# Layer 0 work order: final ada gate chunks moved up among the HGRN output-projection weights, and one fewer plain FFN column pair

A Trainium2 kernel in Tile, reviewed for correctness before it was run.

## The reference

~~~python
import jax
import jax.numpy as jnp
from jax import lax
import numpy as np
D_MODEL = 1024
BATCH = 1
SEQ = 512
DEPTH = 2
N_MIXERS = 2
N_A_LAYERS = (DEPTH + 1) // 2
N_B_LAYERS = DEPTH // 2
HG_EXPAND = 128
HG_HEADS = D_MODEL // HG_EXPAND
HG_KDIM = HG_EXPAND
HG_VDIM = D_MODEL // HG_HEADS
HG_CHUNK = 32
ATT_HEAD_DIM = 128
ATT_HEADS = D_MODEL // ATT_HEAD_DIM
DILATED_GROUPS = ((128, 1), (512, 4), (2048, 16))
N_GROUPS = len(DILATED_GROUPS)
ATT_QKV_COLS = N_GROUPS * 3 * ATT_HEADS * ATT_HEAD_DIM
ROPE_THETA = 500000.0
ROPE_DIM = ATT_HEAD_DIM // 4
D_FF = -(-(8 * D_MODEL) // (3 * 256)) * 256
NORM_EPS = 1e-6
kernel_name = 'hybrid_hgrn2_dilated_attn_block'
def rms_norm(x, g):
    xf = x.astype(jnp.float32)
    y = xf * lax.rsqrt(jnp.mean(xf * xf, axis=-1, keepdims=True) + NORM_EPS)
    return (y * g.astype(jnp.float32)).astype(x.dtype)
def apply_partial_rope(t, cos, sin):
    half = ROPE_DIM // 2
    t1 = t[..., :half]
    t2 = t[..., half:ROPE_DIM]
    return jnp.concatenate([t1 * cos - t2 * sin, t2 * cos + t1 * sin, t[..., ROPE_DIM:]], axis=-1)
def hgrn2_mixer(u, w_in, lb, norm_g, w_out):
    B, S, _ = u.shape
    H, K, C = HG_HEADS, HG_KDIM, HG_CHUNK
    proj = (u @ w_in).astype(jnp.float32).reshape(B, S, 4, H, K)
    q_raw, f_raw, v, g = proj[:, :, 0], proj[:, :, 1], proj[:, :, 2], proj[:, :, 3]
    lb = lb.astype(jnp.float32).reshape(H, K)
    log_f = jnp.log(lb + (1.0 - lb) * jax.nn.sigmoid(f_raw))
    k = (1.0 - lb) * jax.nn.sigmoid(-f_raw)
    q = jax.nn.silu(q_raw)
    NC = S // C
    rs = lambda t: t.reshape(B, NC, C, H, t.shape[-1])
    q, k, v, log_f = rs(q), rs(k), rs(v), rs(log_f)
    b = jnp.cumsum(log_f, axis=2)
    q_dec = q * jnp.exp(b)
    k_inv = k * jnp.exp(-b)
    causal = jnp.tril(jnp.ones((C, C), dtype=bool))
    a = jnp.einsum('bnchk,bnshk->bnhcs', q_dec, k_inv)
    a = jnp.where(causal, a, 0.0)
    o_intra = jnp.einsum('bnhcs,bnshv->bnchv', a, v)
    b_last = b[:, :, -1:]
    k_end = k * jnp.exp(b_last - b)
    chunk_decay = jnp.exp(b_last[:, :, 0])
    def step(state, xs):
        q_c, k_c, v_c, dec = xs
        o_c = jnp.einsum('bchk,bhkv->bchv', q_c, state)
        state = dec[..., None] * state + jnp.einsum('bchk,bchv->bhkv', k_c, v_c)
        return state, o_c
    xs = (jnp.moveaxis(q_dec, 1, 0), jnp.moveaxis(k_end, 1, 0),
          jnp.moveaxis(v, 1, 0), jnp.moveaxis(chunk_decay, 1, 0))
    state0 = jnp.zeros((B, H, K, HG_VDIM), jnp.float32)
    _, o_inter = lax.scan(step, state0, xs)
    o = (o_intra + jnp.moveaxis(o_inter, 0, 1)).reshape(B, S, H, HG_VDIM)
    o = o * lax.rsqrt(jnp.mean(o * o, axis=-1, keepdims=True) + NORM_EPS)
    o = o * norm_g.astype(jnp.float32).reshape(H, HG_VDIM)
    o = o.reshape(B, S, D_MODEL) * jax.nn.silu(g.reshape(B, S, D_MODEL))
    return o.astype(u.dtype) @ w_out
def dilated_group_attention(q, k, v, window, dilation):
    B, S, H, Dh = q.shape
    L = S // dilation
    n_win = window // dilation
    blk = n_win
    nb = -(-L // blk)
    Lp = nb * blk
    def gather(t):
        t = t.reshape(B, L, dilation, H, Dh).transpose(0, 2, 1, 3, 4).reshape(B * dilation, L, H, Dh)
        t = jnp.pad(t, ((0, 0), (0, Lp - L), (0, 0), (0, 0)))
        return t.reshape(B * dilation, nb, blk, H, Dh)
    def with_prev(t):
        prev = jnp.pad(t, ((0, 0), (1, 0), (0, 0), (0, 0), (0, 0)))[:, :-1]
        return jnp.concatenate([prev, t], axis=2)
    qb = gather(q)
    kw = with_prev(gather(k))
    vw = with_prev(gather(v))
    s = jnp.einsum('bnqhd,bnkhd->bnhqk', qb, kw)
    qi = jnp.arange(blk)[:, None]
    ki = jnp.arange(2 * blk)[None, :]
    dist = blk + qi - ki
    band = (dist >= 0) & (dist <= n_win)
    has_prev = (jnp.arange(nb)[:, None, None] > 0) | (ki >= blk)[None]
    valid = band[None] & has_prev
    s = jnp.where(valid[None, :, None], s, -jnp.inf)
    m = jnp.max(s, axis=-1, keepdims=True)
    p = jnp.exp(s - m)
    z = jnp.sum(p, axis=-1, keepdims=True)
    o = jnp.einsum('bnhqk,bnkhd->bnqhd', p, vw) / jnp.swapaxes(z, 2, 3)
    lse = jnp.swapaxes((m + jnp.log(z))[..., 0], 2, 3)
    def scatter_back(t):
        rest = t.shape[3:]
        t = t.reshape(B, dilation, Lp, *rest)[:, :, :L]
        return jnp.moveaxis(t, 1, 2).reshape(B, S, *rest)
    return scatter_back(o), scatter_back(lse)
def dilated_attention_mixer(u, cos, sin, w_in, w_out):
    B, S, _ = u.shape
    proj = (u @ w_in).astype(jnp.float32).reshape(B, S, N_GROUPS, 3, ATT_HEADS, ATT_HEAD_DIM)
    scale = ATT_HEAD_DIM ** -0.5
    outs = []
    lses = []
    for gi, (window, dilation) in enumerate(DILATED_GROUPS):
        q = apply_partial_rope(proj[:, :, gi, 0], cos, sin) * scale
        k = apply_partial_rope(proj[:, :, gi, 1], cos, sin)
        v = proj[:, :, gi, 2]
        o_g, lse_g = dilated_group_attention(q, k, v, window, dilation)
        outs.append(o_g)
        lses.append(lse_g)
    wts = jax.nn.softmax(jnp.stack(lses, axis=0), axis=0)
    o = jnp.einsum('gbsh,gbshd->bshd', wts, jnp.stack(outs, axis=0))
    return o.reshape(B, S, D_MODEL).astype(u.dtype) @ w_out
def swiglu_ffn(u, w_in, w_out):
    gate, up = jnp.split(u @ w_in, 2, axis=-1)
    return (jax.nn.silu(gate) * up) @ w_out
def setup_inputs(seed: int = 0) -> dict:
    key = jax.random.key(seed)
    ks = jax.random.split(key, 16)
    D = D_MODEL
    nrm = jax.random.normal
    x = nrm(ks[0], (BATCH, SEQ, D), jnp.float32)
    c = nrm(ks[1], (BATCH, D), jnp.float32)
    offset = jax.random.randint(ks[2], (BATCH, 1), 0, 1024, dtype=jnp.int32)
    positions = offset + jnp.arange(SEQ, dtype=jnp.int32)[None, :]
    ada_w = nrm(ks[3], (DEPTH, D, 6 * D), jnp.float32) * (0.5 * D ** -0.5)
    ada_b = nrm(ks[4], (DEPTH, 6 * D), jnp.float32) * 0.02
    norm_g = 1.0 + 0.05 * nrm(ks[5], (DEPTH, 4, D), jnp.float32)
    hgrn_w_in = nrm(ks[6], (N_A_LAYERS, D, 4 * D), jnp.float32) * D ** -0.5
    hgrn_lower_bounds = 1.0 + 0.5 * nrm(ks[7], (N_A_LAYERS, D), jnp.float32)
    hgrn_norm_g = 1.0 + 0.05 * nrm(ks[8], (N_A_LAYERS, D), jnp.float32)
    hgrn_w_out = nrm(ks[9], (N_A_LAYERS, D, D), jnp.float32) * D ** -0.5
    attn_w_in = nrm(ks[10], (N_B_LAYERS, D, ATT_QKV_COLS), jnp.float32) * D ** -0.5
    attn_w_out = nrm(ks[11], (N_B_LAYERS, D, D), jnp.float32) * D ** -0.5
    ffn_w_in = nrm(ks[12], (DEPTH, D, 2 * D_FF), jnp.float32) * D ** -0.5
    ffn_w_out = nrm(ks[13], (DEPTH, D_FF, D), jnp.float32) * D_FF ** -0.5
    return {'x': x, 'c': c, 'positions': positions, 'ada_w': ada_w, 'ada_b': ada_b,
            'norm_g': norm_g, 'hgrn_w_in': hgrn_w_in, 'hgrn_lower_bounds': hgrn_lower_bounds,
            'hgrn_norm_g': hgrn_norm_g, 'hgrn_w_out': hgrn_w_out, 'attn_w_in': attn_w_in,
            'attn_w_out': attn_w_out, 'ffn_w_in': ffn_w_in, 'ffn_w_out': ffn_w_out}
def reference(x, c, positions, ada_w, ada_b, norm_g, hgrn_w_in, hgrn_lower_bounds,
              hgrn_norm_g, hgrn_w_out, attn_w_in, attn_w_out, ffn_w_in, ffn_w_out):
    cond = jax.nn.silu(c)
    inv_freq = ROPE_THETA ** (-jnp.arange(0, ROPE_DIM, 2, dtype=jnp.float32) / ROPE_DIM)
    ang = positions.astype(jnp.float32)[..., None] * inv_freq
    cos = jnp.cos(ang)[:, :, None, :]
    sin = jnp.sin(ang)[:, :, None, :]
    lbs = jnp.cumsum(jax.nn.softmax(hgrn_lower_bounds.astype(jnp.float32), axis=0), axis=0)
    lbs = lbs - lbs[0:1]
    h = x
    for layer in range(DEPTH):
        mod = (cond @ ada_w[layer] + ada_b[layer])[:, None, :]
        sh1, sc1, g1, sh2, sc2, g2 = jnp.split(mod, 6, axis=-1)
        u = rms_norm(h, norm_g[layer, 0]) * (1.0 + sc1) + sh1
        idx = layer // N_MIXERS
        if layer % N_MIXERS == 0:
            y = hgrn2_mixer(u, hgrn_w_in[idx], lbs[idx], hgrn_norm_g[idx], hgrn_w_out[idx])
        else:
            y = dilated_attention_mixer(u, cos, sin, attn_w_in[idx], attn_w_out[idx])
        h = h + (1.0 + g1) * rms_norm(y, norm_g[layer, 1])
        u = rms_norm(h, norm_g[layer, 2]) * (1.0 + sc2) + sh2
        y = swiglu_ffn(u, ffn_w_in[layer], ffn_w_out[layer])
        h = h + (1.0 + g2) * rms_norm(y, norm_g[layer, 3])
    return h
_drawn_inputs = setup_inputs
def setup_inputs(seed=0):
    import zlib
    import numpy as np
    out = dict(_drawn_inputs(seed))
    spreads = {}
    factors = {}
    for name, (base, spread) in spreads.items():
        noise = np.random.default_rng([zlib.crc32(name.encode()), seed]).standard_normal(out[name].shape)
        drawn = base * np.exp(spread * noise) if base else spread * noise
        out[name] = jnp.asarray(drawn.astype(out[name].dtype))
    for name, factor in factors.items():
        out[name] = (out[name] * factor).astype(out[name].dtype)
    return out
~~~

## The kernel before

This version passed the check below.

Parts that the change does not touch are left out, as marked.

~~~python
from contextlib import ExitStack
import numpy as np
import concourse.bass as bass
import concourse.tile as tile
from concourse import mybir
from concourse.masks import make_identity
F32 = mybir.dt.float32
F32R = mybir.dt.float32r
I32 = mybir.dt.int32
AF = mybir.ActivationFunctionType
OP = mybir.AluOpType
P = 128
S = 512
D = 1024
KT = D // P
NT = S // P
DFF = 2816
NF = DFF // P
NH = 8
EPS = 1e-6
NEG = -1e30
ORDERED = {mybir.EngineType.PE, mybir.EngineType.Activation, mybir.EngineType.DVE, mybir.EngineType.Pool}
SCALE = 128 ** -0.5
TWO_PI = 2.0 * np.pi
# ... lines 25 to 27 left out
MAGIC = 12582912.0
R0 = 0
class Stream:
    def __init__(self, nc, pool, items, raws, parts):
        self.nc, self.pool, self.items, self.raws, self.parts = nc, pool, items, raws, parts
        self.loaded = 0
        self.done = 0
        self.raw = {}
        self.ready = []
        self.wpos = [i for i, it in enumerate(items) if it[0] == "w"]
        self.taken = 0
    def _load(self, i):
        kind, src = self.items[i][:2]
        if src is None:
            self.raw[i] = None
            return
        t = self.pool.tile([P, 2048], F32, name=f"raw{i}", tag="raw", bufs=self.raws)
# ... lines 45 to 58 left out
    def fill(self):
        real = lambda i: self.items[i][1] is not None
        while self.loaded < len(self.items) and sum(map(real, range(self.done, self.loaded))) + real(self.loaded) <= self.raws:
            self._load(self.loaded)
            self.loaded += 1
    def process_to(self, end):
        while self.done < end:
            self.fill()
            i = self.done
            kind = self.items[i][0]
            t = self.raw.pop(i)
            if kind == "w":
                hi = self.pool.tile([P, 2048], F32R, name=f"hi{i}", tag="hi", bufs=self.parts)
                lo = self.pool.tile([P, 2048], F32R, name=f"lo{i}", tag="lo", bufs=self.parts)
# ... lines 73 to 75 left out
            else:
                self.items[i][2](t)
            self.done += 1
        self.fill()
    def pieces(self, n, flat=False):
        i = self.done
        t = self.raw.pop(i)
        hi = self.pool.tile([P, 2048], F32R, name=f"hi{i}", tag="hi", bufs=self.parts)
        lo = self.pool.tile([P, 2048], F32R, name=f"lo{i}", tag="lo", bufs=self.parts)
        self.ready.append((hi, lo))
        self.done += 1
        rows = 1 if flat else KT
        size = 2048 // rows // n
        cut = lambda a, k: a.rearrange("p (k c) -> p k c", k=rows)[:, :, k * size:(k + 1) * size]
        def pair(k):
            return (lambda: self.nc.scalar.copy(cut(hi, k), cut(t, k)),
                    lambda: self.nc.vector.tensor_sub(cut(lo, k), cut(t, k), cut(hi, k).bitcast(F32)))
        return [pair(k) for k in range(n)]
    def quarters(self):
        assert self.items[self.done][0] == "quarters"
        self.fill()
        self.done += 1
        return self.raw.pop(self.done - 1)
    def part_tiles(self):
        self.count = getattr(self, "count", 0) + 1
        return [self.pool.tile([P, 2048], F32R, name=f"{tag}q{self.count}", tag=tag, bufs=self.parts) for tag in ("hi", "lo")]
    def take(self, ahead=None):
        ahead = self.parts - 1 if ahead is None else ahead
        k = min(self.taken + ahead, len(self.wpos) - 1)
        stop = next((i for i in range(self.done, len(self.items)) if self.items[i][0] == "quarters"), len(self.items))
        self.process_to(min(self.wpos[k] + 1, stop))
        if k == len(self.wpos) - 1:
            self.process_to(stop)
        self.taken += 1
        return self.ready.pop(0)
class Fillers:
    def __init__(self):
        self.at = {}
        self.n = 0
    def add(self, when, fn):
        self.at.setdefault(max(when, self.n), []).append(fn)
    def tick(self):
        for fn in self.at.pop(self.n, []):
            fn()
        self.n += 1
    def drain(self):
        while self.at:
            self.tick()
def block_kernel(tc, x, c, positions, ada_w, ada_b, norm_g, hgrn_w_in, lower, hgrn_norm_g, hgrn_w_out,
                 attn_w_in, attn_w_out, ffn_w_in, ffn_w_out, inv_freq, out):
    nc = tc.nc
    act, dve, pool, pe = nc.scalar, nc.vector, nc.gpsimd, nc.tensor
    x2, out2 = x[0], out[0]
    V4 = lambda t: t.rearrange("p (a b) -> p a b", a=4)
    with ExitStack() as ctx:
        base = ctx.enter_context(tc.tile_pool(name="base", bufs=1))
        wp = ctx.enter_context(tc.tile_pool(name="weights", bufs=1))
        psum = ctx.enter_context(tc.tile_pool(name="psum", bufs=1, space=bass.MemoryType.PSUM))
        dpool = ctx.enter_context(tc.tile_pool(name="scratch", bufs=1, space=bass.MemoryType.DRAM))
        uid = [0]
        def bank(tag):
            uid[0] += 1
            return psum.tile([P, 512], F32, name=f"ps_{tag}{uid[0]}", tag=tag, bufs={"mm": 4, "a": 2, "b": 2}[tag])
        def fresh(p, shape, tag, bufs=1, dt=F32):
            uid[0] += 1
            return p.tile(shape, dt, name=f"{tag}{uid[0]}", tag=tag, bufs=bufs)
        tcx = ctx.enter_context(ExitStack())
        cond_tiles = tcx.enter_context(tc.tile_pool(name="tiled", bufs=1, side="right")).tile([P, KT, 32], F32, name="cond_tiles")
        pre = ctx.enter_context(ExitStack())
        sp = pre.enter_context(tc.tile_pool(name="start", bufs=1, side="right"))
        rowsC = sp.tile([8, P], F32, name="rowsC")
        rowsA = sp.tile([96, P], F32, name="rowsA")
        rowsB = sp.tile([80, P], F32, name="rowsB")
        nc.sync.dma_start(rowsC, c.rearrange("o (k p) -> (o k) p", p=P))
        h = base.tile([P, NT, D], F32, name="h")
        ident = base.tile([P, P], F32, name="ident")
        make_identity(nc, ident)
        ones = base.tile([P, P], F32, name="ones")
        pool.memset(ones, 1.0)
        expo = base.tile([P, 4], F32, name="expo")
        pool.memset(expo, -0.5)
        smallB = base.tile([P, 80], F32, name="smallB")
        ngc = lambda l, v: smallB[:, (l * 4 + v) * 8:(l * 4 + v + 1) * 8]
        hng = smallB[:, 64:72]
        adab = base.tile([P, 96], F32, name="adab")
        abc = lambda l, v: adab[:, (l * 6 + v) * 8:(l * 6 + v + 1) * 8]
        cond = base.tile([P, 8], F32, name="cond")
        shared = base.tile([P, 4, S], F32, name="shared")
        cs = shared[:, 0:2]
        cols = base.tile([P, 8, 8], F32, name="cols")
        accs = {}
        gates = {}
        turns_of_acc = [0]
        def acc_place():
            turns_of_acc[0] += 1
            return shared[:, 2 + turns_of_acc[0] % 2]
        by_pe = lambda l, v: l == 0 and v in (2, 3, 4)
        def ada_groups(l, v, hf, kq):
            def run(raw):
                if kq == 0:
                    accs[l, v, hf] = bank("mm")
                ps, r = accs[l, v, hf], V4(raw)
                for k in range(4):
                    j = slice(32 * k, 32 * k + 32)
                    pe.matmul(ps[j], cond_tiles[:, kq * 4 + k], r[:, k], start=kq == 0, stop=kq == 1,
                              tile_position=(0, 32 * k))
                if kq == 1:
                    accs[l, v, hf] = acc_place()
                    act.copy(accs[l, v, hf], ps)
            return run
        def ada_chunk(l, v, hf, kq):
            if by_pe(l, v):
                return ada_groups(l, v, hf, kq)
            def run(raw):
                if kq == 0:
                    accs[l, v, hf] = acc_place()
                a = accs[l, v, hf]
                r = V4(raw)
                for k in range(4):
                    kt = kq * 4 + k
                    sc = cond[:, kt:kt + 1]
                    if kt == 0:
                        dve.tensor_scalar(a, r[:, k], sc, None, op0=OP.mult)
                    else:
                        dve.scalar_tensor_tensor(a, r[:, k], sc, a, op0=OP.mult, op1=OP.add)
                if kq == 1:
                    pool.partition_all_reduce(a, a, P, bass.bass_isa.ReduceOp.add)
            return run
        def ada_item(l, v, hf, kq):
            src = ada_w[l, kq * 512:(kq + 1) * 512, v * D + hf * 512:v * D + (hf + 1) * 512]
            return ("ada", src.rearrange("(k p) n -> p k n", p=P), ada_chunk(l, v, hf, kq))
        def to_col(dst, rows, k):
            jk = fresh(base, [P, P], "diag", 1)
            dve.tensor_tensor_reduce(jk, rows[:, k * P:(k + 1) * P], ident, 1.0, 0.0, OP.mult, OP.add, dst)
        def col_done(l, v, sl, src=None):
            dst = cols[:, l * 4 + v - (1 if v > 2 else 0), sl]
            dve.tensor_add(dst, dst if src is None else src, abc(l, v)[:, sl])
            if v in (1, 4):
                dve.scalar_tensor_tensor(dst, dst, 1.0, ngc(l, 0 if v == 1 else 2)[:, sl], op0=OP.add, op1=OP.mult)
        def col_fin(l, v, hf):
            def run(_=None):
                a = accs.pop((l, v, hf))
                if by_pe(l, v):
                    b = bank("b")
                    for k in range(4):
                        pe.matmul(b[:, k:k + 1], a[:, k * P:(k + 1) * P], ones[:, 0:1], start=True, stop=True)
                    col_done(l, v, slice(hf * 4, hf * 4 + 4), b[:, 0:4])
                    return
                for k in range(4):
                    c = l * 4 + v - (1 if v > 2 else 0)
                    to_col(cols[:, c, hf * 4 + k:hf * 4 + k + 1], a, k)
                col_done(l, v, slice(hf * 4, hf * 4 + 4))
            return run
        def row_fin(l, v, hf):
            def run(raw):
                if hf == 0:
                    gates[l, v] = fresh(base, [P, D], "gate", 1)
                g = gates[l, v][:, hf * 512:(hf + 1) * 512]
                a = accs.pop((l, v, hf))
                if by_pe(l, v):
                    b = bank("b")
                    pe.matmul(b, ones, a, start=True, stop=True)
                    a = b
                dve.tensor_add(g, a, raw[:, 0:512])
                dve.scalar_tensor_tensor(g, g, 1.0, raw[:, 512:D], op0=OP.add, op1=OP.mult)
            return run
        def fin_item(l, v, hf):
            if v not in (2, 5):
                return ("do", None, col_fin(l, v, hf))
            sl = slice(hf * 512, (hf + 1) * 512)
            b = ada_b[l:l + 1, v * D + hf * 512:v * D + (hf + 1) * 512].broadcast_to((P, 512))
            n = norm_g[l, v // 2 if v == 2 else 3:(2 if v == 2 else 4), sl].broadcast_to((P, 512))
            return ("rows", (b, n), row_fin(l, v, hf))
        def ada_seq(*vecs):
            res, last = [], None
            for l, v in vecs:
                for hf in range(2):
                    res.append([ada_item(l, v, hf, 0)])
                    res.append(([fin_item(*last)] if last else []) + [ada_item(l, v, hf, 1)])
                    last = (l, v, hf)
            return res + [[], [fin_item(*last)]]
        def win(w, c0, n=256):
            return ("w", w[:, c0:c0 + n].rearrange("(k p) n -> p k n", p=P))
        def wtok(w, kq, c0):
            return ("w", w[kq * 512:(kq + 1) * 512, c0:c0 + 512].rearrange("(k p) n -> p k n", p=P))
        def wrow(w, j):
            return ("w", w[j * 256:(j + 1) * 256, :].rearrange("(k p) n -> p k n", p=P))
        def weave(ws, others, first, every=1):
            res, o, n = [], list(others), 0
            for i, w in enumerate(ws):
                res.append(w)
                while i >= first + n * every and o:
                    res += o.pop(0)
                    n += 1
            return res + [i for g in o for i in g]
        items = []
        W = hgrn_w_in[0]
        hg = []
        for p in range(4):
            hg += [win(W, D + p * 256), win(W, p * 256)]
            if p:
                hg.append(win(W, 3 * D + (p - 1) * 256))
        hg.append(win(W, 3 * D + 3 * 256))
        hg_o = [wtok(hgrn_w_out[0], kq, hf * 512) for hf in range(2) for kq in range(2)]
        PLAIN = (3, 2)
        def ffn_ws(l):
            a, w = [], ffn_w_in[l]
            for j in range(PLAIN[l]):
                a += [win(w, j * 256), win(w, DFF + j * 256)]
            for f in range(2 * PLAIN[l], NF):
                a.append(("quarters", tuple(w[:, c:c + P].rearrange("(k p) n -> p k n", p=P) for c in (DFF + f * P, f * P))))
            return a, [wrow(ffn_w_out[l], j) for j in range(NF // 2)]
        items += weave(hg, ada_seq((0, 2), (0, 4), (0, 3)), 1)
        items += hg_o
        f0a, f0b = ffn_ws(0)
        n0 = 2 * PLAIN[0]
        items += weave(f0a[:n0], ada_seq((0, 5)), 2, 1) + f0a[n0:]
        items += weave(f0b[:9], ada_seq((1, 1), (1, 0)), 0, 0.9) + f0b[9:]
        AW = attn_w_in[0]
        def av(g, hf):
            return [wtok(AW, kq, (g * 3 + 2) * D + hf * 512) for kq in range(2)]
        def aqk(g, hd):
            return ("w", tuple(AW[:, (g * 3 + k) * D + hd * P:(g * 3 + k) * D + (hd + 1) * P].rearrange(
                "(k p) n -> p k n", p=P) for k in range(2)))
        at = []
        order = []
        for hd in range(NH):
            if hd == 0:
                for g in range(3):
                    order.append(("v", g, 0))
                    at += av(g, 0)
            for g in range(3):
                order.append(("qk", g, hd))
                at.append(aqk(g, hd))
            if hd == 4:
                for g in range(3):
                    order.append(("v", g, 1))
                    at += av(g, 1)
        items += weave(at, ada_seq((1, 2), (1, 4), (1, 3)), 6, 2)
        items += [wtok(attn_w_out[0], kq, hf * 512) for hf in range(2) for kq in range(2)]
        f1a, f1b = ffn_ws(1)
        items += f1a + weave(f1b[:9], ada_seq((1, 5)), 0) + f1b[9:]
        st = Stream(nc, wp, items, 2, 3)
        fl = Fillers()
        def two_places(name):
            t = base.tile([P, KT * S + 128], F32R, name=name)
            rows = lambda o, n: t[:, o:o + n * S].rearrange("p (k s) -> p k s", k=n)
            return rows(0, KT), (rows(0, 4), rows(4 * S + 112, 4))
        lb = base.tile([P, 8], F32, name="lb")
        omlb = base.tile([P, 8], F32, name="omlb")
        uh, fuh = two_places("uh")
        ul, ful = two_places("ul")
        halves_of = lambda a: (a[:, 0:4], a[:, 4:8])
        mu, fu = (halves_of(uh), halves_of(ul)), (fuh, ful)
        def split(hi, lo, src):
            act.copy(hi, src)
            dve.tensor_sub(lo, src, hi.bitcast(F32))
        def three(ps, ah, al, bh, bl, start, stop):
            pe.matmul(ps, ah, bh, start=start, stop=False)
            pe.matmul(ps, ah, bl, start=False, stop=False)
            pe.matmul(ps, al, bh, start=False, stop=stop)
        EARLY, LATE, ALL = slice(0, 256), slice(256, S), slice(0, S)
        def block(whi, wlo, c0, width, ps=None, tok=ALL, u=mu, kts=range(KT), last=KT - 1):
            ps = bank("mm") if ps is None else ps
            for kt in kts:
                a = kt * width + c0
                three(ps[:, tok], whi[:, a:a + P], wlo[:, a:a + P], *(x[kt // 4][:, kt % 4, tok] for x in u),
                      kt == 0, kt == last)
            return ps
        def rstd_of(dst, ss, n, pl, k):
            v = fresh(pl, [P, k], "rv", 2)
            dve.tensor_scalar(v, ss, 1.0 / n, EPS, op0=OP.mult, op1=OP.add)
            pool.tensor_tensor(dst, v, expo[:, 0:k], op=OP.pow)
        turns = ctx.enter_context(ExitStack())
        class Turn:
            def __init__(self, side, y0, y1, gate, which=None):
                uid[0] += 1
                self.pl = turns.enter_context(tc.tile_pool(name=f"turn{uid[0]}", bufs=1, side=side))
                self.y, self.gate = (y0, y1), gate
                if which:
                    l, v = which
                    self.parts = fu if v == 1 else mu
                    self.A, self.B = cols[:, l * 4 + 2 * v + 1], cols[:, l * 4 + 2 * v]
                self.ss, self.hs, self.yg, self.r, self.xs, self.b, self.u = {}, {}, {}, {}, {}, {}, {}
            def square(self, src, ss):
                junk = fresh(self.pl, [P, 512], "junk", 2, mybir.dt.bfloat16)
                act.activation(junk, src, AF.Square, scale=1.0 / 32, accum_out=ss)
            def sq_y(self, t, k):
                if t not in self.ss:
                    self.ss[t] = fresh(self.pl, [P, 2], "ss", 4)
                self.square(self.y[k][t], self.ss[t][:, k:k + 1])
            def gated(self, t, k):
                self.yg[t, k] = fresh(self.pl, [P, 512], "yg", 6)
                dve.tensor_mul(self.yg[t, k], self.y[k][t], self.gate[:, k * 512:(k + 1) * 512])
            def rstd(self, t, ss):
                v = fresh(self.pl, [P, 1], "rv", 4)
                dve.tensor_scalar(v, ss[t][:, 0:1], ss[t][:, 1:2], EPS, op0=OP.add, op1=OP.add)
                self.r[t] = fresh(self.pl, [P, 1], "rr", 4)
                pool.tensor_tensor(self.r[t], v, expo[:, 0:1], op=OP.pow)
            def r_y(self, t):
                self.rstd(t, self.ss)
            def r_h(self, t):
                self.rstd(t, self.hs)
            def upd(self, t, k):
                c = slice(k * 512, (k + 1) * 512)
                dve.scalar_tensor_tensor(h[:, t, c], self.yg[t, k], self.r[t], h[:, t, c], op0=OP.mult, op1=OP.add)
            def sq_h(self, t, k):
                if t not in self.hs:
                    self.hs[t] = fresh(self.pl, [P, 2], "hs", 4)
                self.square(h[:, t, k * 512:(k + 1) * 512], self.hs[t][:, k:k + 1])
            def upds(self, t):
                for k in range(2):
                    self.upd(t, k)
                    self.sq_h(t, k)
            def xn(self, t):
                self.xs[t] = fresh(self.pl, [P, D], "xn", 2)
                dve.tensor_scalar(self.xs[t], h[:, t], self.r[t], None, op0=OP.mult)
            def flip(self, t, banks):
                self.b[t] = banks
                for kt in range(KT):
                    k = kt % 4
                    pe.transpose(banks[kt // 4][:, k * P:(k + 1) * P], self.xs[t][:, kt * P:(kt + 1) * P], ident)
            def u_of(self, t, q, ks=range(4)):
                if ks[0] == 0:
                    self.u[t, q] = fresh(self.pl, [P, 4, P], "u", 3)
                u, b = self.u[t, q], self.b[t][q]
                for k in ks:
                    kt = q * 4 + k
                    A, B, src = self.A[:, kt:kt + 1], self.B[:, kt:kt + 1], b[:, k * P:(k + 1) * P]
                    if q == 0:
                        act.activation(u[:, k], src, AF.Identity, bias=B, scale=A)
                    else:
                        dve.tensor_scalar(u[:, k], src, A, B, op0=OP.mult, op1=OP.add)
            def parts_of(self, t, q, sub=pool):
                tok = slice(t * P, (t + 1) * P)
                hi, lo = (x[q][:, :, tok] for x in self.parts)
                act.copy(hi, self.u[t, q])
                sub.tensor_sub(lo, self.u[t, q], hi.bitcast(F32))
        def heads_of(otp):
            return [fresh(otp, [P, S], *(("oT", 7) if hd < 6 else ("oT_late", 2))) for hd in range(NH)]
        def mixer_out(oT, otp, groups, gate, l, side, close, tail=None):
            aux = ExitStack()
            oh, ol = [], []
            def parts(n):
                uid[0] += 1
                pp = aux.enter_context(tc.tile_pool(name=f"parts{uid[0]}", bufs=1, side=bass.opposite_side(side)))
                place = not oh
                for _ in range(n):
                    oh.append(fresh(pp, [P, S], f"oh{len(oh)}", 1, F32R))
                if place:
                    pp.tile([P, 72], F32, name=f"pad{uid[0]}")
            def cut(kt):
                ol.append(fresh(otp, [P, S], *(("oT", 7) if kt < 7 else ("oT_late", 2)), F32R))
                split(oh[kt], ol[kt], oT[kt])
            parts(groups[0])
            y0 = [bank("mm") for _ in range(NT)]
            y1 = {}
            def prods(y, t, kt, w):
                tok = slice(t * P, (t + 1) * P)
                c = slice((kt % 4) * 512, (kt % 4 + 1) * 512)
                three(y, oh[kt][:, tok], ol[kt][:, tok], w[0][:, c], w[1][:, c], kt == 0, kt == KT - 1)
            def mm(t, kts):
                if t not in y1:
                    y1[t] = bank("a")
                for kt in kts:
                    prods(y1[t], t, kt, ws[kt // 4])
            if tail is None:
                for kt in range(KT):
                    if kt % 4 == 0:
                        w = st.take()
                    cut(kt)
                    for t in range(NT):
                        prods(y0[t], t, kt, w)
                ws = [st.take(1), st.take(0)]
            else:
                with tc.manual_schedule(engines=ORDERED):
                    for kt in range(3):
                        cut(kt)
                    for kt in range(KT):
                        if kt % 4 == 0:
                            w = st.take(0)
                        if kt == KT - 1:
                            ws = [st.take(0), st.take(0)]
                            mm(0, range(7))
                        for t in range(NT):
                            prods(y0[t], t, kt, w)
                        if kt == 0:
                            for fn in tail[-1]:
                                fn()
                            parts(groups[1])
                        if kt < 4:
                            cut(kt + 3)
                        for fn in tail.get(kt, ()):
                            fn()
                        if kt == 6:
                            cut(7)
                        if kt in (4, 5):
                            for hi_f, lo_f in st.pieces(2, True):
                                hi_f()
                                lo_f()
                            st.fill()
            close()
            n = Turn(side, y0, y1, gate, (l, 1))
            with tc.manual_schedule(engines=ORDERED):
                (hi_a, lo_a), (hi_b, lo_b) = st.pieces(2)
                n.sq_y(0, 0)
                n.gated(0, 0)
                mm(0, range(8) if tail is None else (7,))
                n.sq_y(0, 1)
                n.gated(0, 1)
                n.r_y(0)
                n.sq_y(1, 0)
                n.gated(1, 0)
                n.sq_y(2, 0)
                n.upds(0)
                n.sq_y(3, 0)
                n.gated(2, 0)
# ... lines 493 to 578 left out
        def rotary(pl):
            pos_i = pl.tile([P, S], I32, name="pos_i")
            invf = pl.tile([P, 1], F32, name="invf")
            sgn_i = pl.tile([P, 1], I32, name="sgn_i")
            sgn = pl.tile([P, 1], F32, name="sgn")
# ... lines 584 to 589 left out
            a0 = pl.tile([P, S], F32, name="a0")
            a1 = pl.tile([P, S], F32, name="a1")
# ... lines 592 to 615 left out
        def seven_products(fs, mid, spare, th, tl):
# ... lines 617 to 623 left out
            W = shared.rearrange("p a (b n) -> p (a b) n", b=2)
# ... lines 625 to 722 left out
        def ffn(l, first, close, nxt, side):
            turns.close()
            close()
            with ExitStack() as fx:
                mx = fx.enter_context(ExitStack())
                mp = mx.enter_context(tc.tile_pool(name=f"mid{l}", bufs=1, side=side))
                midt = mp.tile([P, NF, S], F32, name=f"mid{l}")
                mid = lambda f: midt[:, f]
                with ExitStack() as qx:
                    qp = qx.enter_context(tc.tile_pool(name=f"quarters{l}", bufs=1, side=bass.opposite_side(side)))
                    spare = [qp.tile([P, 1536], F32R, name=f"spare{l}{n}") for n in range(2)]
                    sums_t = qp.tile([P, 112 + 8 * 1024], F32R, name=f"sums{l}")[:, 112:]
                    K4 = lambda t: t.rearrange("p (k n) -> p k n", k=4)
                    th, tl = [[K4(sums_t[:, o + k:o + k + 1024]) for k in range(0, 4096, 1024)] for o in (0, 4096)]
                    for j in range(PLAIN[l]):
                        if j == 0:
                            pss = first
# ... lines 740 to 751 left out
                        if j == 0:
                            with tc.manual_schedule(engines=ORDERED):
                                token_sums(th, tl, midt[:, NF - 8:])
                    seven_products(range(2 * PLAIN[l], NF), mid, spare, th, tl)
                fl.drain()
                roll = fx.enter_context(tc.tile_pool(name=f"roll{l}", bufs=1, side=bass.opposite_side(side)))
# ... lines 758 to 764 left out
                NJ = NF // 2
# ... lines 766 to 773 left out
                for j in range(NJ - 2):
                    if j == 2 and l == 0:
                        with tc.tile_pool(name="angles", bufs=1, side=bass.opposite_side(side)) as rp:
# ... lines 777 to 879 left out
        vp = hx.enter_context(tc.tile_pool(name="h_v", bufs=1))
        v_tok = vp.tile([P, NT, D], F32, name="v_tok")
# ... lines 882 to 910 left out
        xnT = sp.tile([P, KT, S], F32, name="xnT")
# ... lines 912 to 981 left out
        lbt = sp.tile([P, 3, 8], F32, name="lbt")
# ... lines 983 to 990 left out
        c0, c1 = slice(0, 512), slice(512, D)
        early, late = slice(0, 256), slice(256, S)
        idle = bank("b")
        def busy(n):
            for _ in range(n):
                pe.matmul(idle[:, 0:P], ones, ones, start=True, stop=True)
        with tc.manual_schedule(engines=ORDERED):
# ... lines 998 to 1037 left out
            x_flip(2, 1)
            u_hi(0, early)
            x_n(3)
            x_evac(2, 0, act)
# ... lines 1042 to 1045 left out
            w_lo(0, pool, c1)
            u_lo(0, dve, early)
            x_flip(3, 0)
            x_flip(3, 1)
# ... lines 1050 to 1115 left out
            for k in (KT - 2, KT - 1):
                for which in range(3):
                    v_pass(k, which, 1, 3)
            for (hf, t), b in vbanks.items():
                (act.copy if hf == 0 else dve.tensor_copy)(v_tok[:, t, hf * 512:(hf + 1) * 512], b)
        pre.close()
        otp = hx.enter_context(tc.tile_pool(name="h_ot", bufs=1))
        oT = heads_of(otp)
        cx = hx.enter_context(ExitStack())
        qp = cx.enter_context(tc.tile_pool(name="h_q", bufs=1))
        cp = cx.enter_context(tc.tile_pool(name="h_core", bufs=1))
        sb = cx.enter_context(tc.tile_pool(name="h_brief", bufs=1))
        sc = cx.enter_context(tc.tile_pool(name="h_briefest", bufs=1))
        causal = sc.tile([P, P], F32, name="causal")
        pool.affine_select(causal, ones, [[1, P]], OP.is_ge, 0.0, base=0, channel_multiplier=-1)
        head = sc.tile([P, S], F32, name="head")
# ... lines 1132 to 1256 left out
        LAG = 2
        fl.n = 0
        for p in range(4):
            tiles = []
            whi, wlo = st.take()
            for k in range(2):
                ps = block(whi, wlo, k * P, 256)
                T = fresh(sb, [P, S], "T", 3)
                K = fresh(sc, [P, S], "K", 2)
# ... lines 1266 to 1270 left out
            for k in range(2):
                ps = block(whi, wlo, k * P, 256)
                Q = fresh(qp, [P, S], "Q", 2)
# ... lines 1274 to 1295 left out
        scr = dpool.tile([NH, 2, S, 2], F32, name="scr")
        heads = {}
        L4 = lambda a: a.rearrange("p (l r) -> p r l", r=4)
        def open_attention():
            ctx.enter_context(hx)
            otp = hx.enter_context(tc.tile_pool(name="a_ot", bufs=1))
# ... lines 1302 to 1304 left out
            vp = cx.enter_context(tc.tile_pool(name="a_v", bufs=1))
            V.extend(vp.tile([P, NT, 512], F32, name=f"V{g}") for g in range(3))
# ... lines 1307 to 1318 left out
        ap = cx.enter_context(tc.tile_pool(name="a_core", bufs=1))
        mkx = cx.enter_context(ExitStack())
        mk = mkx.enter_context(tc.tile_pool(name="a_short", bufs=1))
        maskN = mk.tile([P, 256], F32, name="maskN")
        maskR = mk.tile([P, 256], F32, name="maskR")
        tmpx = ExitStack()
        mt = tmpx.enter_context(tc.tile_pool(name="a_masks", bufs=1))
        zero = mt.tile([P, P], F32, name="zero")
# ... lines 1327 to 1331 left out
        lq = mt.tile([P, P], I32, name="lq")
        pool.iota(lq, [[1, P]], base=P, channel_multiplier=-1)
        dve.tensor_scalar(lq, lq, 3, None, op0=OP.bitwise_and)
        lqf = mt.tile([P, P], F32, name="lqf")
# ... lines 1336 to 1338 left out
        tmpx.close()
        def qk_evac(ps, g, k, pair):
            tl = fresh(mk, [P, S], "qk", 6)
            scale = SCALE if k == 0 else 1.0
            if k == 0:
                pair.append(fresh(mk, [64, S], "turning", 2))
            act.activation(*((tl, ps) if g == 0 else (V4(tl), L4(ps))), AF.Copy, scale=scale)
            act.activation(pair[0][k * 32:k * 32 + 32], ps[0:32], AF.Copy, scale=scale)
            pair.append(tl)
            return tl
        def turn_pair(g, pair):
            both = pair[0]
            rot = fresh(mk, [64, S], "rot", 1)
            dve.stream_shuffle(rot, both, [(i + 16) % 32 for i in range(32)])
# ... lines 1353 to 1355 left out
            for k in range(2):
                dst, src = pair[1 + k][0:32], both[k * 32:k * 32 + 32]
                act.copy(*((dst, src) if g == 0 else (V4(dst), L4(src))))
        def scores(hd, g):
# ... lines 1360 to 1411 left out
        def weights_of(own, other):
            M = fresh(ap, [P, NT], "wM", 2)
# ... lines 1414 to 1475 left out
        for kind, g, i in order[1:]:
# ... lines 1477 to 1490 left out
            whi, wlo = st.take()
            pair = []
            for k in range(2):
                ps = block(whi, wlo, k * D, P)
                heads[i]["qk"[k], g] = qk_evac(ps, g, k, pair)
                if k == 1:
                    turn_pair(g, pair)
                fl.tick()
        fl.at.clear()
# ... lines 1500 to 1503 left out
_INS = ['x', 'c', 'positions', 'ada_w', 'ada_b', 'norm_g', 'hgrn_w_in', 'hgrn_lower_bounds', 'hgrn_norm_g',
        'hgrn_w_out', 'attn_w_in', 'attn_w_out', 'ffn_w_in', 'ffn_w_out']
TC_ARGS = dict(schedule_with_timeline_sim=True)
_OUTS = [((1, S, D), 'float32')]
def _inv_freq():
    f = (500000.0 ** (-np.arange(0, 32, 2, dtype=np.float64) / 32)).astype(np.float32)
    return np.tile(f, 8).reshape(P, 1)
def kernel(**inputs):
# ... lines 1512 to 1519 left out
    for name, a in arrays.items():
        args.append(nc.dram_tensor(name, a.shape, mybir.dt.from_np(a.dtype), kind="ExternalInput").ap())
    for i, (shape, dtype) in enumerate(_OUTS):
        args.append(nc.dram_tensor(f"out_{i}_dram", shape, mybir.dt.from_np(np.dtype(dtype)), kind="ExternalOutput").ap())
# ... lines 1524 to 1528 left out
~~~

## The change

The change lets layer 0's FFN use the seven-product path for 18 of its 22 feature blocks, as layer 1 already does, by setting `PLAIN = (2, 2)`. The shorter plain section leaves less room for the `ada_w` chunks of vector (0, 5). Those four chunks are therefore streamed earlier, one before each HGRN output-projection weight. Their two finishing steps, which add the bias row into the gate and multiply by the norm row, stay in the FFN's part of the stream.

~~~diff
--- before.py
+++ after.py
@@ -276,21 +276,21 @@
             if p:
                 hg.append(win(W, 3 * D + (p - 1) * 256))
         hg.append(win(W, 3 * D + 3 * 256))
         hg_o = [wtok(hgrn_w_out[0], kq, hf * 512) for hf in range(2) for kq in range(2)]
-        PLAIN = (3, 2)
+        PLAIN = (2, 2)
         def ffn_ws(l):
             a, w = [], ffn_w_in[l]
             for j in range(PLAIN[l]):
                 a += [win(w, j * 256), win(w, DFF + j * 256)]
             for f in range(2 * PLAIN[l], NF):
                 a.append(("quarters", tuple(w[:, c:c + P].rearrange("(k p) n -> p k n", p=P) for c in (DFF + f * P, f * P))))
             return a, [wrow(ffn_w_out[l], j) for j in range(NF // 2)]
         items += weave(hg, ada_seq((0, 2), (0, 4), (0, 3)), 1)
-        items += hg_o
+        early = [ada_item(0, 5, hf, kq) for hf in range(2) for kq in range(2)]
+        items += [i for pair in zip(early, hg_o) for i in pair]
         f0a, f0b = ffn_ws(0)
-        n0 = 2 * PLAIN[0]
-        items += weave(f0a[:n0], ada_seq((0, 5)), 2, 1) + f0a[n0:]
+        items += f0a[:3] + [fin_item(0, 5, 0)] + f0a[3:] + [fin_item(0, 5, 1)]
         items += weave(f0b[:9], ada_seq((1, 1), (1, 0)), 0, 0.9) + f0b[9:]
         AW = attn_w_in[0]
         def av(g, hf):
             return [wtok(AW, kq, (g * 3 + 2) * D + hf * 512) for kq in range(2)]
~~~

## The check

The check is the build for the chip, then a run in the instruction-level simulator with its race detector on. The run must end, and the outputs must be finite and agree with the reference within bounds. The ways it can end:

A. it passes
B. a data race: two accesses to the same memory (SBUF, PSUM or DRAM) that nothing orders, a PSUM bank conflict among them
C. a semaphore race: a wait that different increments can meet, or an increment or clear that is not ordered with a wait and can change what the wait sees
D. deadlock or hang: instructions wait on each other for ever, whether the build finds the cycle, the simulator stops, or the run times out
E. NaN or inf turns up in an output or on the way
F. wrong values: finite, but they differ from the reference by more than the check allows
G. a read of memory that was never written or still holds another tile's data, or an access out of bounds
H. the build refuses the kernel: no space, an operand or instruction that the hardware rules do not allow, or a check of the builder such as low-precision accumulation
I. the chip stops the program with an error

## The review, before the run

**Stream order in the layer 0 mixer.** The items are now ada, w, ada, w, ada, w, ada, w. On the `tail is None` path, the default `st.take()` calls reach `hg_o[2]` at kt 0 and `hg_o[3]` at kt 4. All four ada items have then run, and `st.pieces(2)` finds `f0a[0]`. On the `tail` path, `st.pieces(2, True)` would pop an ada tile as a weight. `fl.at.clear()` and the early-closed `mkx` pool suggest that attention is the tail user, so this is probably safe.

**First FFN weights.** `f0a[0]`, `f0a[1]` and `f0a[2]` are still adjacent, as before, so hidden `pieces` calls on them see the same kinds of item. The fourth plain weight comes directly before the first "quarters" item. `take` stops there, so the assertion in `quarters()` holds.

**PLAIN = 2.** Layer 1 already runs with 18 quarters, f = 4..21. The token-sum scratch `midt[:, NF - 8:]` covers f = 14..21 and does not meet the plain outputs 0..3. No pool changes size.

**Gate slot.** The tag "gate" has one buffer. `fin_item(0, 5, 0)` now sits before `f0a[3]`, so a default `take` of `f0a[1]` processes it. If that take is in `ffn`, the reads of gate (0, 2) by `gated` already precede it. A take inside the ordered mixer section, ahead of a later `gated`, could deadlock. That seems unlikely.

**Name reuse.** `early` is a list here and later a slice. The list is consumed by `zip` before the slice is assigned, so this is safe.

**Accumulator places.** `acc_place` alternates `shared[:, 3]` and `shared[:, 2]`. The six layer 0 halves before these use turns 1 to 6. Half (0, 5, 0) takes turn 7, `shared[:, 3]`. Half (0, 5, 1) takes turn 8, `shared[:, 2]`. The earlier tenants, (0, 3, 0) and (0, 3, 1), are finished earlier in the item order.

**Lifetime of the second half: the least trusted place.** `f0a` holds four plain weights and then 18 quarters items. The new line is `f0a[:3] + [fin_item(0, 5, 0)] + f0a[3:] + [fin_item(0, 5, 1)]`, so the second finish follows every quarters item. The sum for (0, 5, 1) must therefore survive in `shared[:, 2]` through all of `seven_products`.

That function takes `W = shared.rearrange("p a (b n) -> p (a b) n", b=2)`, which is the whole tile as eight chunks of 256. Chunks 4 and 5 are exactly `shared[:, 2]`. A 256-wide chunk matches half the tokens, so W looks like scratch for product sums, perhaps four per block in two sets.

The old order finished both halves before the first quarters item. Both layers put their next ada chunks after the quarters, so no accumulator was ever live while W was in use.

If W touches chunk 4 or 5, the accumulator is overwritten. Accesses to one tile are ordered by Tile, so there is no race, and the scratch is finite, so there is no NaN. `row_fin` would add scratch into columns 512..1023 of gate (0, 5). That gate multiplies the layer 0 FFN branch, so half of `h` would be wrong by far more than rounding. The change is safe only if the hidden lines avoid chunks 4 and 5, and no visible line shows that.

**Item after the quarters.** The item after the quarters used to be a weight and is now a "rows" item. `take` handles it, but a hidden `pieces` call there would use it as a weight.

**Numerics.** Seven products on two more blocks use the same arithmetic that layer 1 already passes with.

Chances: A 26%, B 1%, C 1%, D 4%, E 1%, F 59%, G 2%, H 5%, I 1%.

Forecast: F

## The result

The version gave wrong values.

~~~text
output 0 (1, 512, 1024): relative error 7.191e-01 (under 2e-2 is asked for); farthest at (0, 489, 642): 24.304235458374023 for 1.8849189281463623
~~~

## The repair

A later version passed the same check. Against the failing version:

~~~diff
--- before.py
+++ after.py
@@ -281,21 +281,21 @@
         def ffn_ws(l):
             a, w = [], ffn_w_in[l]
             for j in range(PLAIN[l]):
                 a += [win(w, j * 256), win(w, DFF + j * 256)]
             for f in range(2 * PLAIN[l], NF):
                 a.append(("quarters", tuple(w[:, c:c + P].rearrange("(k p) n -> p k n", p=P) for c in (DFF + f * P, f * P))))
             return a, [wrow(ffn_w_out[l], j) for j in range(NF // 2)]
         items += weave(hg, ada_seq((0, 2), (0, 4), (0, 3)), 1)
         early = [ada_item(0, 5, hf, kq) for hf in range(2) for kq in range(2)]
-        items += [i for pair in zip(early, hg_o) for i in pair]
+        items += hg_o[:2] + early[:2] + hg_o[2:3] + early[2:] + hg_o[3:]
         f0a, f0b = ffn_ws(0)
-        items += f0a[:3] + [fin_item(0, 5, 0)] + f0a[3:] + [fin_item(0, 5, 1)]
+        items += f0a[:3] + [fin_item(0, 5, 0)] + f0a[3:4] + [fin_item(0, 5, 1)] + f0a[4:]
         items += weave(f0b[:9], ada_seq((1, 1), (1, 0)), 0, 0.9) + f0b[9:]
         AW = attn_w_in[0]
         def av(g, hf):
             return [wtok(AW, kq, (g * 3 + 2) * D + hf * 512) for kq in range(2)]
         def aqk(g, hd):
             return ("w", tuple(AW[:, (g * 3 + k) * D + hd * P:(g * 3 + k) * D + (hd + 1) * P].rearrange(
                 "(k p) n -> p k n", p=P) for k in range(2)))
         at = []
         order = []
~~~

## Why

The fault is the placement of one finishing step in the item list:

`items += f0a[:3] + [fin_item(0, 5, 0)] + f0a[3:] + [fin_item(0, 5, 1)]`

With `PLAIN = (2, 2)`, `f0a` holds four plain weights and then 18 "quarters" items, f = 4..21. The slice `f0a[3:]` therefore contains the last plain weight and all the quarters items. `Stream` consumes items strictly in order through `self.done`, so `fin_item(0, 5, 1)` cannot run until all 18 quarters items have been popped.

The value that step needs lives in `shared`. `acc_place` returns `shared[:, 2 + turns_of_acc[0] % 2]`. By the visible lines, the halves of (0, 2), (0, 4) and (0, 3) use turns 1 to 6. Half (0, 5, 0) takes turn 7, which is `shared[:, 3]`, and half (0, 5, 1) takes turn 8, which is `shared[:, 2]`. The next accumulator turns belong to (1, 1), later in the list, so no other ada chunk overwrites this sum.

`seven_products` runs in between and takes a view of the whole of `shared`: `W = shared.rearrange("p a (b n) -> p (a b) n", b=2)`. Chunks 4 and 5 of W are `shared[:, 2]`. The finished sum is replaced by product scratch. `row_fin` then adds the bias row to that scratch, adds 1 and multiplies by the norm row, and the result goes into columns 512 to 1023 of the gate of layer 0's FFN.

That gate multiplies the FFN branch that is added into `h`, so half the columns of `h` are wrong after layer 0, and layer 1 spreads smaller errors to the rest. The farthest element in the message is column 642, inside that half: 24.304235458374023 for 1.8849189281463623. The scratch is finite and was written, so there is no NaN and no refused read. All of it is one tile, whose accesses are ordered, so no race is reported.

Before the change, `weave(f0a[:n0], ada_seq((0, 5)), 2, 1) + f0a[n0:]` put both finishing steps ahead of the first quarters item. No accumulator was live while W was in use.

The line of the repair that cures this is `f0a[3:4] + [fin_item(0, 5, 1)] + f0a[4:]`. It puts the second finishing step after the fourth plain weight and before the first quarters item. Items are consumed in order, and the assertion in `quarters` holds only once every item before the first quarters item is done, so the gate is complete before that item is handed out. This removes the overlap of lifetimes; it does not hide it. `PLAIN = (2, 2)` stays, so the plain count was not wrong in itself.

The other changed line, `hg_o[:2] + early[:2] + hg_o[2:3] + early[2:] + hg_o[3:]`, moves the first three ada chunks later among the output-projection weights and leaves the fourth just before the last weight. By the visible lines it has nothing to do with the fault. In both orders the four chunks come after `fin_item(0, 3, 1)` and before `f0a[0]`, and they take the same two places. It alters when the work is issued.

The two lines were run only together, and the second alone was not run. The statements that write W are left out, so the overwriting of chunks 4 and 5 is inferred: W is the only visible user of `shared[:, 2]` between the sum and its reader, and the repair moves the reader ahead of it. A hidden `pieces` call that took the "rows" item as a weight would have left the gate's second half unwritten, which does not fit a finite result.

## On a chip

Yes. The order of the sum, the scratch writes and the late read is fixed by the code, so a chip would compute the same wrong gate half and raise no error. This rests on the printed code and on the inference about W above; no run on a chip is shown.

## The review in hindsight

The review forecast F and named the cause. The step that decided it was to follow the second half through the new list ("the second finish follows every quarters item") and to count the accumulator turns to `shared[:, 2]`. It then computed that chunks 4 and 5 of `W` are that same memory. It also saw why the old order was safe, since both halves finished before the first quarters item, and why the symptom would be finite wrong values in columns 512..1023 and not a race or NaN. The farthest element, column 642, agrees.

It rightly marked the use of W's chunks as unconfirmed, because those lines are left out. It could have said how its other worry, a `pieces` call on the "rows" item after the quarters, would end: the two rows fill only half of the raw tile, and the copy's read of the other half would be refused. That would not have changed the forecast.

## What to carry to other kernels

When work items are moved in an ordered stream, write down for each moved value the span from its first write to its last read, and look for every other user of that memory within the span. A buffer that is both an accumulator and whole-tile scratch through a `rearrange` view is safe only while the two uses are kept apart by order, and that order may be stated nowhere but in the item list. Automatic ordering of accesses to one SBUF tile prevents a race but does not protect a live value from a later writer. Check slices such as `f0a[3:]` by counting what they contain after a parameter like `PLAIN` changes.
